# A change to a kernel

A Trainium2 kernel in raw Bass. Each change is traced through the code before it is run; then its result is given, and at the end why.

## The inputs

From the reference program:

~~~python
D_MODEL = 1024
BATCH = 1
SEQ = 256
DEPTH = 2
CHUNK = 64
MEM_LEN = 256
Q_BLOCK = 128
RMS_EPS = 1e-6
NEG_INF = -1e30
FOX_HEAD_DIM = 64
FOX_HEADS = (D_MODEL // 2) // FOX_HEAD_DIM
DIFF_QK_DIM = 64
DIFF_V_DIM = 2 * DIFF_QK_DIM
DIFF_HEADS = (D_MODEL // 2) // DIFF_V_DIM
ATTN_IN_WIDTH = 3 * FOX_HEADS * FOX_HEAD_DIM + FOX_HEADS + DIFF_HEADS * (4 * DIFF_QK_DIM + DIFF_V_DIM)
MLSTM_HEADS = 4
MLSTM_V_DIM = D_MODEL // MLSTM_HEADS
MLSTM_QK_DIM = MLSTM_V_DIM // 2
MLSTM_CONV = 4
MLSTM_IN_WIDTH = 2 * MLSTM_HEADS * MLSTM_QK_DIM + 2 * MLSTM_HEADS * MLSTM_V_DIM + 2 * MLSTM_HEADS
XATTN_HEADS = 4
XATTN_HEAD_DIM = D_MODEL // XATTN_HEADS
D_FF = 256 * math.ceil(8 * D_MODEL / 3 / 256)
FFN_CONV = 3
N_EVEN = (DEPTH + 1) // 2
N_ODD = DEPTH // 2
GRID_W = 64
CTX_LEN = 256
ROPE_BASE = 10000.0
EPS = 1e-6
MLA_HEADS = 8
MLA_NOPE = 64
MLA_ROPE = 32
MLA_QK = MLA_NOPE + MLA_ROPE
MLA_V = 64
MLA_Q_RANK = 384
MLA_KV_RANK = 256
GQA_HEADS = 8
GQA_KV_HEADS = 2
def setup_inputs(seed=0):
    out = dict(first_inputs(seed))
    for name, value in second_inputs(seed + 1).items():
        if name != "x":
            out[name + "_2"] = value
    return out
def setup_inputs(seed=0):
    import zlib
    import numpy as np
    out = dict(_drawn_inputs(seed))
    spreads = {}
    factors = {'mix_norm': 2.738,
     'xattn_norm': 8.0,
     'mem_norm': 8.0,
     'ffn_norm': 3.289,
     'diff_lk1': 8.0,
     'diff_lq2': 8.0,
     'diff_subln': 5.982,
     'mlstm_b_i': 64.0,
     'mlstm_head_norm': 8.0,
     'ffn_conv_b': 3.367,
     'final_norm': 2.994,
     'ctx_2': 3.317,
     'b_mod_2': 4.074,
     'g_norm1_2': 8.0,
     'g_norm2_2': 6.572,
     'g_cq_2': 8.0,
     'g_ckv_2': 8.0,
     'g_qn_mla_2': 8.0,
     'g_kn_mla_2': 8.0,
     'g_qn_gqa_2': 8.0,
     'g_kn_gqa_2': 8.0,
     'conv_b_2': 8.0}
    for name, (base, spread) in spreads.items():
        noise = np.random.default_rng([zlib.crc32(name.encode()), seed]).standard_normal(out[name].shape)
        drawn = base * np.exp(spread * noise) if base else spread * noise
        out[name] = __import__('jax').numpy.asarray(drawn.astype(out[name].dtype))
    for name, factor in factors.items():
        out[name] = (out[name] * factor).astype(out[name].dtype)
    return out
~~~

## The kernel

This version passes the check below. Parts that the changes do not touch are left out, as marked.

~~~python
from contextlib import ExitStack
import numpy as np
import concourse.bass as bass
from concourse import mybir
F32 = mybir.dt.float32
ALU = mybir.AluOpType
ACT = mybir.ActivationFunctionType
AX_X = mybir.AxisListType.X
P = 128
D = 1024
DK = D // P
T = 256
# ... lines 13 to 18 left out
RING = 4
LAG = 3
LAMBDA_INIT = 0.2
# ... lines 22 to 83 left out
def small_columns():
    sizes = {"ones": 2 * P, "eps": 8}
# ... lines 86 to 89 left out
    sizes["first"] = 0
# ... lines 91 to 97 left out
    sizes["subln"] = 1
# ... lines 99 to 127 left out
EPS_OF = {"plain": 0, "subln": 1, "q_mla": 2, "q_gqa": 3, "one": 4}
SUBLN_SCALE = 1.0 / (1.0 - LAMBDA_INIT) ** 2
MLA_QK = 96
GQA = 64
EPS_VALUE = {"plain": EPS, "subln": EPS * SUBLN_SCALE, "q_mla": EPS * MLA_QK, "q_gqa": EPS * GQA, "one": 1.0}
class Counts:
# ... lines 134 to 136 left out
    def tick(self, sem, *label):
        self.value[sem] = self.value.get(sem, 0) + 1
        assert label not in self.found, label
        self.found[label] = (sem, self.value[sem], 0)
        if self.open is not None:
            self.open.append(label)
        return self.handles[sem], 1
# ... lines 144 to 148 left out
    def of(self, *label, turn=0, back=0):
        if self.known is None:
            return self.handles["tensor_done"], 1
        sem, value, per_turn = self.known[label]
        return self.handles[sem], value + (turn - back) * per_turn if per_turn else value
    def loop(self, eng, start, turns):
        return Loop(self, eng, start, turns)
class Loop:
# ... lines 157 to 159 left out
        self.before = dict(self.c.value)
# ... lines 161 to 163 left out
    def __exit__(self, *a):
        self.fori.__exit__(*a)
        c = self.c
        per = {s: v - self.before.get(s, 0) for s, v in c.value.items()}
# ... lines 168 to 173 left out
def two_blocks(nc, x_in, mem_in, ctx_in, small_in, weights_in, mod_in, out, known):
# ... lines 175 to 179 left out
    with ExitStack() as ctx:
# ... lines 181 to 188 left out
        tick, of = C.tick, C.of
        TD, SD, VD, GD = "tensor_done", "scalar_done", "vector_done", "gpsimd_done"
# ... lines 191 to 193 left out
        SQ = sb("SQ", [P, DK, 2 * T])
# ... lines 195 to 197 left out
        PTR = sb("probs_t", [P, 2, 512])
        RT = sb("rms", [P, 2, 512])
        W8 = PTR[0:8, 0, :]
# ... lines 201 to 207 left out
        PS = ctx.enter_context(nc.psum_tensor("PS", [P, 8, 512], F32))
# ... lines 209 to 214 left out
        MEM = SQ[:, :, T:2 * T]
# ... lines 216 to 222 left out
        OG = area(12288, DK, T)
# ... lines 224 to 237 left out
        OF = SQ[:, 0:4, :]
# ... lines 239 to 243 left out
        def sm(name, parts=P, first=0):
            a, n = cols[name]
            return small[first:parts, a:a + n]
# ... lines 247 to 250 left out
        def eps_col(kind, lo=0, hi=P):
            return col("eps", EPS_OF[kind], lo, hi)
# ... lines 253 to 283 left out
        def tensor_norm(pe, s, units):
            for u, un in enumerate(units):
                bank = 6 + u % 2
                claim(pe, bank)
                last = len(un["pieces"]) - 1
                pieces = [0, last] if last else [0]
                n = sum(len(un["pieces"][j][2]) for j in pieces)
                i = 0
                for j in pieces:
                    chunks = un["pieces"][j][2]
                    pe.wait_ge(*(of(s, "summed", u, last - 1) if j == 0 and last > 1 else of(s, "sq", u, j)))
                    for chunk in chunks:
                        mm = pe.matmul(PS[0:un["parts"], bank, 0:un["n"]], un["ones"], chunk,
                                       start=i == 0, stop=i == n - 1)
                        i += 1
                mm.then_inc(*tick(TD, s, "ms", u))
                lend(bank, (s, "w", u))
        def scalar_norm(act, s, units, after=()):
            for label in after:
                act.wait_ge(*of(*label))
            def squares(u):
                un = units[u]
                if u >= un["ring"]:
                    act.wait_ge(*of(s, "rstd", u - un["ring"]))
                for j, (src, sq, _) in enumerate(un["pieces"]):
                    for label in un["ready"][j]:
                        act.wait_ge(*of(*label))
                    act.activation(sq, src, ACT.Square).then_inc(*tick(SD, s, "sq", u, j))
            def root(u):
                un = units[u]
                act.wait_ge(*of(s, "ms", u))
                if u >= 2:
                    act.wait_ge(*of(s, "rstd_used", u - 2))
                bank = 6 + u % 2
                act.activation(RT[0:un["parts"], u % 2, 0:un["n"]], PS[0:un["parts"], bank, 0:un["n"]], ACT.Sqrt,
                               bias=eps_col(un["eps"], 0, un["parts"]), scale=un["scale"])\
                    .then_inc(*tick(SD, s, "rt", u))
            def shifts(u):
                for j, (o, _, _, shift, _) in enumerate(units[u]["outs"]):
                    if shift is not None:
                        act.wait_ge(*of(s, "scaled", u, j))
                        act.activation(o, o, ACT.Identity, bias=shift).then_inc(*tick(SD, s, "out", u, j))
            for u in range(len(units) + 1):
                if u < len(units):
                    squares(u)
                if u >= 1:
                    root(u - 1)
                    shifts(u - 1)
        def gpsimd_norm(pool, s, units):
            for u, un in enumerate(units):
                total = un["pieces"][0][1]
                for j in range(1, len(un["pieces"]) - 1):
                    pool.wait_ge(*(of(s, "sq", u, j)))
                    if j > 1:
                        pool.wait_ge(*of(s, "summed", u, j - 1))
                    pool.tensor_tensor(total, total, un["pieces"][j][1], ALU.add)\
# ... lines 340 to 346 stand in the diff
                refine(dve, s, u, r, w, PS[0:un["parts"], 6 + u % 2, 0:un["n"]], un)
                dve.wait_ge(*of(s, "rstd", u))
                for j, (o, src, gain, shift, c) in enumerate(un["outs"]):
                    op = dve.scalar_tensor_tensor(out=o, in0=src, scalar=gain, in1=r[:, c], op0=ALU.mult,
                                                  op1=ALU.mult)
                    op.then_inc(*tick(VD, s, "scaled" if shift is not None else "out", u, j))
                C.found[(s, "rstd_used", u)] = C.found[(s, "scaled" if shift is not None else "out", u, j)]
        def add_head_norm(s, groups):
            flat = [(g, i, u) for g, gr in enumerate(groups) for i, u in enumerate(gr["units"])]
            first = [sum(len(gr["units"]) for gr in groups[:g]) for g in range(len(groups))]
            R = RT[0:8]
            def pick(gr, i, parts):
                if gr.get("halves"):
                    return sm("pick_halves")[0:parts, 6 - 2 * i:14 - 2 * i]
                return sm("pick")[0:parts, 7 - i:15 - i]
            def tensor(pe):
                for g in range(len(groups) + 1):
                    if g < len(groups):
                        gr = groups[g]
                        claim(pe, 6 + g % 2)
                        last = len(gr["units"]) - 1
                        for i, (ap, _, _) in enumerate(gr["units"]):
                            u = first[g] + i
                            pe.wait_ge(*of(s, "sq", u))
                            parts = ap.shape[0]
                            mm = pe.matmul(PS[0:8, 6 + g % 2, 0:gr["n"]], pick(gr, i, parts),
                                           SQ[0:parts, u % 8, 0:gr["n"]], start=i == 0, stop=i == last)
                            mm.then_inc(*tick(TD, s, "ms_part", u))
                        lend(6 + g % 2, (s, "w", g))
                    if g >= 1:
                        gr = groups[g - 1]
                        pe.wait_ge(*of(s, "rstd", g - 1))
                        for i, (ap, _, _) in enumerate(gr["units"]):
                            u = first[g - 1] + i
                            bank = u % 6
                            claim(pe, bank)
                            parts = ap.shape[0]
                            lhs = sm("select")[0:8, 2 * i * P + 64:2 * i * P + 64 + P] if gr.get("halves") \
                                else select[0:8, i, 0:parts]
                            pe.matmul(PS[0:parts, bank, 0:gr["n"]], lhs, R[:, (g - 1) % 2, 0:gr["n"]], start=True,
                                      stop=True).then_inc(*tick(TD, s, "spread", u))
                            lend(bank, (s, "out", u))
            def scalar(act):
                def root(g):
                    gr = groups[g]
                    act.wait_ge(*of(s, "ms_part", first[g] + len(gr["units"]) - 1))
                    if g >= 2:
                        act.wait_ge(*of(s, "spread", first[g - 1] - 1))
                    act.activation(R[:, g % 2, 0:gr["n"]], PS[0:8, 6 + g % 2, 0:gr["n"]], ACT.Sqrt,
                                   bias=eps_col(gr["eps"], 0, 8), scale=gr["scale"]).then_inc(*tick(SD, s, "rt", g))
                for g in range(len(groups) + 1):
                    if g < len(groups):
                        for i, (ap, _, ready) in enumerate(groups[g]["units"]):
                            u = first[g] + i
                            for label in ready:
                                act.wait_ge(*of(*label))
                            if u >= 8:
                                act.wait_ge(*of(s, "ms_part", u - 8))
                            act.activation(SQ[0:ap.shape[0], u % 8, 0:groups[g]["n"]], ap, ACT.Square)\
                                .then_inc(*tick(SD, s, "sq", u))
                        root(g)
# ... lines 408 to 414 stand in the diff
                    for i, (ap, gain, _) in enumerate(gr["units"]):
                        u = first[g] + i
                        dve.wait_ge(*of(s, "spread", u))
                        dve.scalar_tensor_tensor(out=ap, in0=ap, scalar=gain,
                                                 in1=PS[0:ap.shape[0], u % 6, 0:gr["n"]], op0=ALU.mult,
                                                 op1=ALU.mult).then_inc(*tick(VD, s, "out", u))
            add(tensor=tensor, scalar=scalar, vector=vector)
# ... lines 422 to 435 stand in the diff
            c0 = segs[0] * T
            per = 2 if len(segs) == 1 else 1
            pieces = [(src[:, m:m + per, c0:c0 + n], SQ[:, m:m + per, c0:c0 + n],
                       [SQ[:, i, c0:c0 + n] for i in range(m, m + per)]) for m in range(0, DK, per)]
            outs = [(dst[:, m, seg[g]], src[:, m, seg[g]], gain(m, g), shift(m, g) if shift else None,
                     slice(g * T - c0, g * T - c0 + T)) for m in range(DK) for g in segs]
            return [dict(pieces=pieces, parts=P, ones=ones, n=n, scale=1.0 / D, eps="plain", outs=outs,
                         ready=ready, ring=2)]
        def tensor_linear(pe, s, jobs):
            for j, job in enumerate(jobs):
                claim(pe, job["bank"])
                last = len(job["groups"]) - 1
                for i, (o, terms) in enumerate(job["groups"]):
                    for k, (lhs, rhs, label) in enumerate(terms):
                        if label is not None and j == 0 and i == 0:
                            pe.wait_ge(*of(*label))
                        for need in job.get("needs", {}).get((i, k), []):
                            pe.wait_ge(*of(*need))
                        if isinstance(lhs, int):
                            t = next_tiles(pe)
                            l, r = t[:, 0:lhs], rhs
                        elif isinstance(rhs, int):
                            if rhs == 0:
                                r = slots[Stream.slab % 2][:, (Stream.tile - 4) * P:Stream.tile * P]
                            else:
# ... lines 461 to 472 left out
                        elif streams and not job.get("again"):
                            used(mm)
                lend(job["bank"], *[(s, "read", j, r) for r in range(len(job["reads"]))])
        def reads_linear(eng, sem, which, s, jobs):
            for j, job in enumerate(jobs):
                waited = False
                for r, (w, op) in enumerate(job["reads"]):
                    if w != which:
                        continue
                    if not waited:
                        eng.wait_ge(*of(s, "job", j))
                        for label in job.get("after", []):
# ... lines 485 to 513 left out
        def tensor_up(pe, s, norm, segs):
            n = T * len(segs)
            mod = int(s[1]) if s[0] == "a" else None
            ring = 4 if n == T else 2
# ... lines 518 to 524 left out
            def pair(p, turn, slot, tile, landed):
                if tile == 0:
                    pe.wait_ge(sems[f"landed{slot}"], landed)
                if turn is not None and p < ring:
                    pe.wait_ge(*of(s, "conv", PAIRS - ring + p, turn=turn, back=1))
                elif turn is not None:
                    pe.wait_ge(*of(s, "conv", p - ring, turn=turn))
                else:
                    j, t = pair_turn(p - ring)
                    pe.wait_ge(*of(s, "conv", j, turn=t))
                i = p % ring
# ... lines 536 to 565 left out
            for p in range(FM - ring, FM):
                i = p % ring
                for b in ([i] if n == T else [2 * i, 2 * i + 1]):
                    lend(b, (s, "conv", p) if p >= PAIRS * TURNS else (s, "conv_last", p))
        def up_buffers(p, n, ring):
            i = p % ring
# ... lines 572 to 579 left out
        def up_steps(eng, body, after=None):
# ... lines 581 to 598 left out
        def scalar_up(act, s, block, segs):
            n, taps, centre = conv_spec(block, segs)
            ring = 4 if n == T else 2
            def body(p, turn, m):
                ps, hb = up_buffers(p, n, ring)
                act.wait_ge(*here(s, "pair", p, turn))
                act.wait_ge(*earlier(s, "h", p, turn, 2))
                for half in range(2):
                    act.activation(hb[:, half, :], ps[:, half, :], ACT.Identity, bias=conv_col(s, m, half, 3),
                                   scale=conv_col(s, m, half, centre)).then_inc(*tick(SD, s, "bias", p, half))
                act.wait_ge(*here(s, "conv", p, turn))
                act.activation(hb[:, 0, :], hb[:, 0, :], ACT.Gelu_apprx_tanh if block == "a" else ACT.Silu)\
                    .then_inc(*tick(SD, s, "act", p))
            up_steps(act, body)
        def vector_up(dve, s, block, segs):
            n, taps, centre = conv_spec(block, segs)
            ring = 4 if n == T else 2
            def shifted(ap, lo, hi):
                return ap.rearrange("p (g t) -> p g t", t=T)[:, :, lo:hi]
            def body(p, turn, m):
                ps, hb = up_buffers(p, n, ring)
                for t, (c, d) in enumerate(taps):
                    for half in range(2):
                        if t == 0:
                            dve.wait_ge(*of(s, "bias", p, 1, turn=turn if turn is not None else 0))
# ... lines 624 to 627 left out
                        op = dve.scalar_tensor_tensor(
                            out=o, in0=shifted(ps[:, half, :], lo + d, hi + d), scalar=conv_col(s, m, half, c),
                            in1=o, op0=ALU.mult, op1=ALU.add)
# ... lines 631 to 643 left out
            for p in range(FM - ring, PAIRS * TURNS):
                sem, v, per = C.found[(s, "conv", p % PAIRS)]
                C.found[(s, "conv_last", p)] = (sem, v + per * (TURNS - 1), 0)
        def gpsimd_up(pool, s, segs):
            n = T * len(segs)
            def body(p, turn, m):
# ... lines 650 to 652 left out
                pool.tensor_tensor(dst, hb[:, 0, :], hb[:, 1, :], ALU.mult).then_inc(*tick(GD, s, "h", p))
            up_steps(pool, body)
        SBANK, TBANK, OBANK = 0, 3, 5
        def tensor_attention(pe, s, units, ready=()):
            for label in ready:
                pe.wait_ge(*of(*label))
            def scores(u):
# ... lines 660 to 662 left out
                for label in un.get("ready", []):
# ... lines 664 to 682 left out
            def values(u):
# ... lines 684 to 688 left out
                for r0, r1, c0, c1, v, t0, a, z in un["values"]:
                    mm = pe.matmul(PS[r0:r1, bank, c0:c1], v, PTR[:, u % 2, t0:t0 + c1 - c0],
# ... lines 691 to 701 left out
        def scalar_attention(act, s, units):
            def exps(u):
# ... lines 704 to 706 left out
                if un["kind"] == "mlstm":
                    for i, (c0, c1, _) in enumerate(un["rows"]):
                        op = act.activation(pr[:, c0:c1], pr[:, c0:c1], ACT.Exp, bias=un["bias"][i])
                    op.then_inc(*tick(SD, s, "exp", u))
# ... lines 711 to 715 left out
                for i, (c0, c1, _) in enumerate(un["rows"]):
                    op = act.activation(pr[:, c0:c1], src[:, c0:c1], ACT.Exp, bias=st_min[:, u % RING, i:i + 1],
                                        scale=-1.0, accum_out=st_sum[:, u % RING, i:i + 1])
                op.then_inc(*tick(SD, s, "exp", u))
                if src is not pr:
                    C.found[(s, "scores_read", u)] = C.found[(s, "exp", u)]
            def output(u):
                un = units[u]
                if un["out_last"]:
                    act.wait_ge(*of(s, "values", u))
                    act.activation(un["dst"], un["src"](PS[:, OBANK + un["out"] % 2, :]), ACT.Copy)\
                        .then_inc(*tick(SD, s, "out", un["out"]))
# ... lines 728 to 732 left out
        def vector_attention(dve, s, units):
# ... lines 734 to 761 left out
            def recip(u):
# ... lines 763 to 768 left out
                if un["kind"] == "mlstm":
                    pr = PR[:, u % RING, :]
                    bank = PS[:, SBANK + u % 3, :]
                    for i, (c0, c1, _) in enumerate(un["rows"]):
                        op = dve.tensor_tensor_reduce(pr[:, c0:c1], bank[:, c0:c1], pr[:, c0:c1], 1.0, 0.0,
                                                      ALU.mult, ALU.add, sums[:, i:i + 1])
                    op.then_inc(*tick(VD, s, "scores_read", u))
                    dve.wait_ge(*of(s, "scores_read", u))
                    dve.scalar_tensor_tensor(out=sums, in0=sums, scalar=-1.0, in1=sums, op0=ALU.mult,
# ... lines 778 to 781 left out
                dve.reciprocal(rec, sums).then_inc(*tick(VD, s, "rec", u))
                if un["kind"] == "minus_lambda":
                    dve.wait_ge(*of(s, "rec", u))
                    dve.tensor_scalar(rec, rec, tiny[:, 8:9], None, ALU.mult).then_inc(*tick(VD, s, "rec2", u))
            def copy_t(u):
# ... lines 787 to 791 left out
                dve.tensor_copy(PTR[:, u % 2, 0:n], PS[:, TBANK + u % 2, 0:n])\
# ... lines 793 to 800 left out
        def gpsimd_attention(pool, s, units):
            for u, un in enumerate(units):
                pool.wait_ge(*of(s, "rec2" if un["kind"] == "minus_lambda" else "rec", u))
                for i, (c0, c1, _) in enumerate(un["rows"]):
                    pr = PR[:, u % RING, c0:c1]
                    op = pool.tensor_scalar(pr, pr, st_rec[:, u % RING, i:i + 1], None, ALU.mult)
                op.then_inc(*tick(GD, s, "probs", u))
        def feature_jobs(rhs, ready, n_tiles, reads, k_tiles=DK, segs=(0,), bank0=0, width=P, j0=0):
# ... lines 809 to 811 left out
            for j in range(n_tiles // per):
                bank = (bank0 + j) % 4
                groups = [(PS[0:width, bank, i * n:(i + 1) * n], [(width, rhs(k), ready(k)) for k in range(k_tiles)])
# ... lines 815 to 829 left out
        def tensor_tokens(pe, s, lhs, token_tiles, k_tiles, halves, bank0, cols_n=512, ready=None):
            for h in range(halves):
                base_slab, base_tile = Stream.slab, Stream.tile
                for t in range(token_tiles):
# ... lines 834 to 836 left out
                    for k in range(k_tiles):
                        if ready and h == 0 and t == 0:
                            pe.wait_ge(*of(*ready(k)))
# ... lines 840 to 851 left out
        def reads_tokens(act, s, dsts, bank0, cols_n=512):
            for j, dst in enumerate(dsts):
                act.wait_ge(*of(s, "tok", j))
                act.activation(dst, PS[:, (bank0 + j) % 4, 0:cols_n], ACT.Copy).then_inc(*tick(SD, s, "tokread", j))
        prog = {"tensor": [], "scalar": [], "vector": [], "gpsimd": []}
        def add(**parts):
            for e, f in parts.items():
                prog[e].append(f)
        def add_norm(s, units, after=()):
            add(tensor=lambda pe: tensor_norm(pe, s, units), scalar=lambda a: scalar_norm(a, s, units, after),
                vector=lambda d: vector_norm(d, s, units), gpsimd=lambda p: gpsimd_norm(p, s, units))
        def add_linear(s, jobs):
            add(tensor=lambda pe: tensor_linear(pe, s, jobs),
                scalar=lambda a: reads_linear(a, SD, "scalar", s, jobs),
                vector=lambda d: reads_linear(d, VD, "vector", s, jobs))
        def add_tokens(s, lhs, token_tiles, k_tiles, halves, bank0, dsts, cols_n=512, ready=None):
            add(tensor=lambda pe: tensor_tokens(pe, s, lhs, token_tiles, k_tiles, halves, bank0, cols_n, ready),
                scalar=lambda a: reads_tokens(a, s, dsts, bank0, cols_n))
        def add_attention(s, units, ready=()):
            add(tensor=lambda pe: tensor_attention(pe, s, units, ready),
# ... lines 872 to 881 left out
        def add_out(s, rhs, ready, k_tiles, segs, gate=None, needs=None):
            def reads(j, bank):
# ... lines 884 to 889 left out
                for i in range(per):
                    for g in segs:
                        m = j * per + i
                        src = PS[:, bank, (i * T if per == 2 else g * T):][:, 0:T]
                        out.append(("vector", lambda e, m=m, g=g, src=src: e.scalar_tensor_tensor(
                            out=X[:, m, seg[g]], in0=src, scalar=gate(m, g), in1=X[:, m, seg[g]],
                            op0=ALU.mult, op1=ALU.add)))
                return out
            jobs = feature_jobs(rhs, ready or (lambda k: None), DK, reads, k_tiles=k_tiles, segs=segs)
# ... lines 899 to 908 left out
        def attention_unit(kind, scores, rows_, blocks, values, out_, first, last, dst, src, **more):
            return dict(kind=kind, scores=scores, rows=rows_, blocks=blocks, values=values, out=out_,
                        out_first=first, out_last=last, dst=dst, src=src, **more)
# ... lines 912 to 948 left out
        def cross_units():
            units = []
            for h in range(4):
# ... lines 952 to 960 left out
                units.append(attention_unit("plain", sc, [(0, T, None), (T, 2 * T, None)], FULL_BLOCKS, vals, h,
# ... lines 962 to 964 left out
        def lstm_units():
            units = []
            for h in range(4):
# ... lines 968 to 977 left out
                bias = [tiny[:, 16 + 4 * i + h:17 + 4 * i + h] for i in range(2)]
                floor = tiny[:, 24 + h:24 + h + 5:4]
                units.append(attention_unit("mlstm", sc, tri_rows("mask_decay"), TRI_BLOCKS, vals, h, True, True,
                                            O1[:, 2 * h:2 * h + 2, :],
                                            lambda b: b.rearrange("p (i t) -> p i t", i=2),
                                            decay=dec, bias=bias, floor=floor))
# ... lines 984 to 986 left out
        def vector_start(dve):
# ... lines 988 to 990 left out
            dve.tensor_tensor(tiny[:, 0:2], small[:, a:a + 2], small[:, a + 2:a + 4], ALU.mult)\
                .then_inc(*tick(VD, "lambda", "products"))
            for l in range(2):
                for i, n in enumerate(("qn_mla", "qn_gqa")):
                    dve.tensor_scalar(tiny[:, 40 + 2 * l + i:41 + 2 * l + i], col(f"g_{n}{l}"), -1.0, None,
                                      ALU.mult).then_inc(*tick(VD, "neg_gain", l, i))
# ... lines 997 to 1000 left out
            dve.tensor_scalar(tiny[:, 8:9], tiny[:, 4:5], -LAMBDA_INIT, None, ALU.add)\
                .then_inc(*tick(VD, "lambda", "ready"))
# ... lines 1003 to 1008 left out
        def scalar_start(act):
            act.wait_ge(sems["loaded_rest"], 16)
            act.wait_ge(*of("lambda", "sums"))
            act.activation(tiny[:, 2:4], PS[:, 5, 0:2], ACT.Exp).then_inc(*tick(SD, "lambda", "exps"))
            act.wait_ge(*of("zeros"))
            act.activation(SC[:, :, 0:2], sm("c").rearrange("p (k g) -> p k g", g=2), ACT.Silu)\
                .then_inc(*tick(SD, "silu_c"))
        add(scalar=first_columns, vector=first_columns, tensor=first_columns)
        def add_modulation(l):
# ... lines 1018 to 1028 left out
            def vector(dve):
                for r in range(MOD_GROUPS // 2):
                    dve.wait_ge(*of(s, "modcols", r))
                    for a in range(2):
                        q = 2 * r + a
                        src = PS[:, 4 + r % 2, a * T:(a + 1) * T].rearrange("p (h j c) -> p h j c", h=2, j=4)
                        bias = sm(f"b_mod{l}")[:, 8 * q:8 * q + 8].rearrange("p (j h) -> p h j", h=2)
                        for g in range(2):
                            dst = MOD[:, l, 8 * q:8 * q + 8, g].rearrange("p (j h) -> p h j", h=2)
                            op = dve.tensor_tensor(dst, src[:, :, :, g], bias, ALU.add)
                    op.then_inc(*tick(VD, s, "modbias", r))
                dve.wait_ge(*of(s, "modbias", MOD_GROUPS // 2 - 1))
                for g in range(2):
                    for n in range(2):
                        op = dve.scalar_tensor_tensor(
                            out=GAIN[:, l, n, :, g], in0=MOD[:, l, 24 * n + 8:24 * n + 16, g], scalar=1.0,
                            in1=sm(f"g_norm{n + 1}{l}"), op0=ALU.add, op1=ALU.mult)
# ... lines 1046 to 1049 left out
        for l in range(2):
            s = f"memnorm{l}"
            add(scalar=lambda a: a.wait_ge(sems["loaded_mem"], 16))
            pieces = [(MEM[:, m:m + 2, :], SQ[:, m:m + 2, 0:T], [SQ[:, m, 0:T], SQ[:, m + 1, 0:T]])
                      for m in range(0, DK, 2)]
            un = dict(pieces=pieces, parts=P, ones=ones, n=T, scale=1.0 / D, eps="plain", ring=2,
                      ready=[[]] * 4,
# ... lines 1057 to 1070 left out
            ready = at_out(s, DK)
            xn = lambda k: XN[:, k, 0:T]
            if l == 0:
                fw = sm("fox_w").rearrange("p (k h) -> p k h", k=DK)
                gates = dict(bank=4, groups=[(PS[0:8, 4, 0:T], [(fw[:, k, :], xn(k), ready(k)) for k in range(DK)])],
                             reads=[("vector", lambda e: e.tensor_scalar(rows[0:8, 3, :], PS[0:8, 4, 0:T],
                                                                        col("fox_bf", 0, 0, 8), None, ALU.add))])
                add_linear("foxgate", [gates])
                add_log_sigmoid("fox", add, C, tick, of, rows, 8, 3, ("foxgate", "read", 0, 0), eps_col)
                def vector_fox_sum(dve):
                    dve.tensor_tensor_scan(rows[0:8, 0, :], select_ones(rows), rows[0:8, 3, :], 0.0, ALU.mult,
                                           ALU.add).then_inc(*tick(VD, "fox", "F"))
                    dve.wait_ge(*of("fox", "F"))
                    dve.tensor_scalar(rows[0:8, 1, :], rows[0:8, 0, :], -1.0, None, ALU.mult)\
                        .then_inc(*tick(VD, "fox", "minus_F"))
                def select_ones(_):
                    a = cols["ones"][0]
                    return small[0:8, a:a + T]
                add(vector=vector_fox_sum)
                def fox_reads(j, bank):
                    src = copies(None, bank)
                    kind, t = (j // 2) % 2, 2 * (j % 2) + 4 * (j // 4)
                    if kind == 0:
                        return [("scalar", act_op(Q1[:, t:t + 2, :], src, scale=-0.125))]
                    return [("vector", copy_op(K1[:, t:t + 2, :], src))]
                add_linear("foxin", feature_jobs(xn, lambda k: None, 16, fox_reads))
                add_tokens("foxin", lambda k, t: XN[:, k, t * P:(t + 1) * P], 2, DK, 2, 0,
                           [V1[:, t, h * 512:(h + 1) * 512] for h in range(2) for t in range(2)])
                add_attention("fox", fox_units(), [("fox", "minus_F"), ("lambda", "ready"), ("foxin", "read", 5, 0),
                                                   ("foxin", "read", 7, 0), ("foxin", "tokread", 3)])
                un = [dict(pieces=[(O1[:, 4 + h, :], SQ[:, h, 0:T], [SQ[:, h, 0:T]])], parts=P, ones=ones, n=T,
                           scale=SUBLN_SCALE / P, eps="subln", ring=4, ready=[[("fox", "out", 4 + h)]],
                           outs=[(O1[:, 4 + h, :], O1[:, 4 + h, :], col("subln"), None, slice(0, T))])
                      for h in range(4)]
                add_norm("subln", un)
                add_out("mixout0", lambda k: O1[:, k, :],
                        lambda k: ("fox", "out", 3) if k < 4 else ("subln", "out", k - 4, 0), DK, [0])
            else:
                lw = sm("lstm_w").rearrange("p (k h) -> p k h", k=DK)
                gates = dict(bank=4, groups=[(PS[0:4, 4, i * T:(i + 1) * T],
                                              [(lw[:, k, 4 * i:4 * i + 4], xn(k), ready(k)) for k in range(DK)])
                                             for i in range(2)],
                             reads=[("vector", lambda e: e.tensor_scalar(rows[0:4, 4, :], PS[0:4, 4, 0:T],
                                                                        col("lstm_bi", 0, 0, 4), None, ALU.add)),
                                    ("vector", lambda e: e.tensor_scalar(rows[0:4, 3, :], PS[0:4, 4, T:2 * T],
                                                                        col("lstm_bf", 0, 0, 4), None, ALU.add))])
                add_linear("lstmgate", [gates])
                add_log_sigmoid("lstm", add, C, tick, of, rows, 4, 3, ("lstmgate", "read", 0, 1), eps_col)
                def vector_lstm_rows(dve):
                    a = cols["ones"][0]
                    one = small[0:4, a:a + T]
                    r = lambda i: rows[0:4, i, :]
                    dve.tensor_tensor_scan(r(0), one, r(3), 0.0, ALU.mult, ALU.add).then_inc(*tick(VD, "lstm", "F"))
                    dve.wait_ge(*of("lstm", "F"))
                    dve.tensor_tensor(r(2), r(4), r(0), ALU.subtract).then_inc(*tick(VD, "lstm", "G"))
                    dve.wait_ge(*of("lstm", "G"))
                    dve.tensor_tensor_scan(r(5), one, r(2), 0.0, ALU.mult, ALU.max).then_inc(*tick(VD, "lstm", "M"))
                    dve.wait_ge(*of("lstm", "M"))
                    dve.scalar_tensor_tensor(out=r(6), in0=r(0), scalar=-1.0, in1=r(5), op0=ALU.mult,
                                             op1=ALU.subtract).then_inc(*tick(VD, "lstm", "minus_m"))
                    dve.tensor_scalar(r(5), r(5), -1.0, None, ALU.mult).then_inc(*tick(VD, "lstm", "minus_M"))
                    dve.wait_ge(*of("lstm", "columns"))
                    dve.tensor_copy(tiny[:, 16:32], PS[:, 5, 0:16]).then_inc(*tick(VD, "lstm", "columns_read"))
                def scalar_lstm_rows(act):
                    act.wait_ge(*of("lstm", "minus_m"))
                    act.activation(rows[0:4, 7, :], rows[0:4, 6, :], ACT.Exp).then_inc(*tick(SD, "lstm", "floor"))
# ... lines 1137 to 1151 left out
                def lstm_reads(j, bank):
                    out_ = []
                    for i in range(2):
                        m = 2 * j + i
                        dst = SQ[:, m, 0:T]
                        out_.append(("scalar", act_op(dst, PS[:, bank, i * T:(i + 1) * T], ACT.Copy,
                                                      scale=tap(m, 3))))
                    return out_
                jobs = feature_jobs(xn, lambda k: None, 8, lstm_reads)
                def vector_conv(dve):
                    for j in range(4):
                        bank = j % 4
                        dve.wait_ge(*of("lstmqk", "read", j, 1))
                        for c, d in ((2, 1), (1, 2), (0, 3)):
                            for i in range(2):
# ... lines 1167 to 1169 left out
                                o = SQ[:, m, d:T]
                                dve.scalar_tensor_tensor(out=o, in0=PS[:, bank, i * T:(i + 1) * T - d],
                                                         scalar=tap(m, c), in1=o, op0=ALU.mult, op1=ALU.add)\
                                    .then_inc(*tick(VD, "lstmconv", c, m))
                def tensor_qk(pe, jobs=jobs):
                    tensor_linear(pe, "lstmqk", jobs)
                    for j in range(4):
                        lend(j, ("lstmconv", 0, 2 * j + 1))
                    tensor_lstm_rows(pe)
                def scalar_silu(act):
                    for m in range(0, 8, 2):
                        act.wait_ge(*of("lstmconv", 0, m + 1))
                        dst = (Q1 if m < 4 else K1)[:, m % 4:m % 4 + 2, :]
                        act.activation(dst, SQ[:, m:m + 2, 0:T], ACT.Silu).then_inc(*tick(SD, "lstmsilu", m))
                def gpsimd_qscale(pool):
                    for m in range(0, 4, 2):
                        pool.wait_ge(*of("lstmsilu", m))
                        pool.tensor_scalar(Q1[:, m:m + 2, :], Q1[:, m:m + 2, :], float(P) ** -0.5, None, ALU.mult)\
                            .then_inc(*tick(GD, "lstmq", m))
                add(tensor=tensor_qk, scalar=lambda a, jobs=jobs: reads_linear(a, SD, "scalar", "lstmqk", jobs),
                    vector=vector_conv, gpsimd=gpsimd_qscale)
                add(scalar=scalar_silu)
                add_tokens("lstmin", lambda k, t: XN[:, k, t * P:(t + 1) * P], 2, DK, 2, 0,
                           [V1[:, t, h * 512:(h + 1) * 512] for h in range(2) for t in range(2)])
                add_linear("lstmog", feature_jobs(xn, lambda k: None, 8, lambda j, bank: [
                    ("scalar", act_op(OG[:, 2 * j:2 * j + 2, :], copies(None, bank), ACT.Sigmoid))]))
                add_attention("lstmatt", lstm_units(), [("lstm", "columns_read"), ("lstmsilu", 6), ("lstmq", 2),
                                                        ("lstmin", "tokread", 3)])
                un = [dict(pieces=[(O1[:, 2 * h:2 * h + 2, :], SQ[:, 2 * h:2 * h + 2, 0:T],
                                    [SQ[:, 2 * h, 0:T], SQ[:, 2 * h + 1, 0:T]])], parts=P, ones=ones, n=T,
                           scale=1.0 / 256, eps="plain", ring=4, ready=[[("lstmatt", "out", h)]],
                           outs=[(O1[:, 2 * h + i, :], O1[:, 2 * h + i, :], col("head_norm", 2 * h + i), None,
                                  slice(0, T)) for i in range(2)]) for h in range(4)]
                add_norm("headnorm", un)
                def gpsimd_gate(pool):
                    for h in range(4):
                        pool.wait_ge(*of("headnorm", "out", h, 1))
                        pool.wait_ge(*of("lstmog", "read", h, 0))
                        o = O1[:, 2 * h:2 * h + 2, :]
                        pool.tensor_tensor(o, o, OG[:, 2 * h:2 * h + 2, :], ALU.mult)\
                            .then_inc(*tick(GD, "lstmgated", h))
                add(gpsimd=gpsimd_gate)
                add_out("mixout1", lambda k: O1[:, k, :], lambda k: ("lstmgated", k // 2), DK, [0])
            s = f"xnorm{l}"
            add_norm(s, norm_x(s, X, XN, lambda m, g, l=l: col(f"xattn_norm{l}", m),
                               after_out(f"mixout{l}", [0], None), [0]))
            add_linear(f"xq{l}", feature_jobs(xn, at_out(s, DK), 8, lambda j, bank: [
                ("scalar", act_op(Q1[:, 2 * j:2 * j + 2, :], copies(None, bank), scale=-0.0625))]))
            add_attention(f"xatt{l}", cross_units(), [(f"xq{l}", "read", 3, 0), (f"memkv{l}", "read", 3, 0),
                                                      (f"memkv{l}", "tokread", 3)])
            add_out(f"xo{l}", lambda k: O1[:, k, :], lambda k, l=l: (f"xatt{l}", "out", k // 2), DK, [0])
            s = f"fnorm{l}"
            add_norm(s, norm_x(s, X, XN, lambda m, g, l=l: col(f"ffn_norm{l}", m),
                               after_out(f"xo{l}", [0], None), [0]))
            add_ffn(f"a{l}", "a", [0], lambda m, s=s: [(s, "out", 0, m)])
            add_modulation(l)
            prev_ready = after_out(f"da{l}", [0], None)
        add_norm("final", norm_x("final", X, X, lambda m, g: col("final_norm", m), prev_ready, [0]))
# ... lines 1228 to 1240 left out
        for l in range(2):
# ... lines 1242 to 1250 left out
            ready = lambda k, s=s: (s, "out", 0, 2 * k + 1)
# ... lines 1252 to 1259 left out
            jobs = feature_jobs(both, ready, 4, lambda j, bank: kv_reads(j, bank) or [], segs=[0, 1])
# ... lines 1261 to 1289 left out
            units = [dict(pieces=[(CKV, SQ[:, 0:2, :], [SQ[:, 0, :], SQ[:, 1, :]])], parts=P, ones=ones, n=512,
                          scale=1.0 / 256, eps="plain", ring=2, ready=[[(f"kv{l}", "read", 1, 0)]],
                          outs=[(CKV[:, i, :], CKV[:, i, :], col(f"g_ckv{l}", i), None, slice(0, 512))
                                for i in range(2)]),
                     dict(pieces=[(CQ[:, :, 0:nq], SQ[:, 2:5, 0:nq], [SQ[:, i, 0:nq] for i in (2, 3, 4)])], parts=P,
                          ones=ones, n=nq, scale=1.0 / 384, eps="plain", ring=2,
                          ready=[[q_read(0), q_read(1), q_read(2)]],
# ... lines 1297 to 1329 left out
            def scalar_low(act, s=s, nq=nq):
                for m in range(1, 4, 2):
                    act.wait_ge(*of(s, "k", m))
                    for i in range(2):
                        act.activation(KA[0:64, 2 * m + i, :], PS[64 * i:64 * i + 64, m, :], ACT.Copy)\
                            .then_inc(*tick(SD, s, "kread", 2 * m + i))
                reads_tokens(act, s, [VA[:, t, :] for t in range(4)], 0)
                for h in range(1, 8, 2):
                    act.wait_ge(*of(s, "q", h))
                    act.activation(QM[0:96, h, 0:nq], PS[0:96, h % 4, 0:nq], ACT.Copy)\
                        .then_inc(*tick(SD, s, "qread", h))
# ... lines 1341 to 1353 left out
            groups = [
                dict(n=512, scale=1.0 / 96, eps="plain", units=[
                    (KA[0:96, h, :], kn, [(s, "kread", h), (f"kv{l}", "read", 2, h)]) for h in range(8)]),
                dict(n=nq, scale=1.0, eps="q_mla", units=[
                    (QM[0:96, h, 0:nq], qn, [(s, "qread", h)]) for h in range(8)]),
                dict(n=512, scale=1.0 / 64, eps="plain", halves=True, units=[
                    (KG, kg, [(f"kv{l}", "read", 3, 0)])]),
                dict(n=nq, scale=1.0, eps="q_gqa", halves=True, units=[
# ... lines 1362 to 1366 left out
            TMP = SQ
# ... lines 1368 to 1374 left out
            def gpsimd_rope(pool, ro=ro, s=s):
                for u, (ap, r0, r1, rot, cs, sn) in enumerate(ro):
# ... lines 1377 to 1379 left out
                    pool.tensor_tensor(ap[r0:r1, 0:T], ap[r0:r1, 0:T], cs[r0:r1, :], ALU.mult)\
                        .then_inc(*tick(GD, s, "cos", u))
            def vector_rope(dve, u, ro=ro, s=s):
                if u < len(ro):
# ... lines 1384 to 1387 left out
                    dve.tensor_tensor(TMP[r0:r1, 4 + u % 4, 0:T], PS[r0:r1, u % 4, 0:T], sn[r0:r1, :], ALU.mult)\
# ... lines 1389 to 1423 left out
            def scalar_four(act, s4=s4, fu=fu):
                for u, (g, g4) in enumerate(fu):
# ... lines 1426 to 1428 left out
                    act.activation(AB[:, u % 2, :, :], PS[:, 4 + u % 2, :].rearrange("p (l e) -> p l e", l=2),
                                   ACT.Copy).then_inc(*tick(SD, s4, "ab", u))
# ... lines 1431 to 1448 left out
            for fam in range(2):
                for t in range(4):
                    heads = [2 * t, 2 * t + 1] if fam == 0 else [t, t + 4]
                    for g in segs:
                        for i, h in enumerate(heads):
# ... lines 1454 to 1461 left out
                            if g == 0:
                                for qt in range(2):
# ... lines 1464 to 1466 left out
                                    units.append(attention_unit(
                                        "plain", sc, [(0, 512, None)], [(b * P, b * P) for b in range(4)], vals,
                                        n_out, i == 0 and qt == 0, i == 1 and qt == 1, dst, lambda b: b[:, 0:T]))
                            else:
# ... lines 1471 to 1473 left out
                                units.append(attention_unit(
                                    "plain", sc, [(0, T, None), (T, 2 * T, None)], FULL_BLOCKS, vals, n_out,
# ... lines 1476 to 1506 left out
            def scalar_merge(act, s=s, nq=nq, gate_ps=gate_ps, wide=wide):
                for u in range(len(steps)):
# ... lines 1509 to 1511 left out
                    act.activation(GT[:, u % 3, 0:nq], gate_ps(u), ACT.Sigmoid).then_inc(*tick(SD, s, "sig", u))
            def vector_merge(dve, s=s, nq=nq, branch_ps=branch_ps):
                for u, (m, b) in enumerate(steps):
# ... lines 1515 to 1517 left out
                    dve.tensor_tensor(dst, GT[:, u % 3, 0:nq], branch_ps(u), ALU.mult)\
# ... lines 1519 to 1554 left out
        def _(sp):
            sp.dma_start(MEM, mem_in.rearrange("p (k t) -> p k t", t=T)).then_inc(sems["loaded_mem"], 16)
            first = cols["first"][0]
            sp.dma_start(small[:, 0:first], small_in[:, 0:first]).then_inc(sems["loaded_small"], 16)
# ... lines 1559 to 1576 left out
            while g < len(table):
                stage = table[g][0]
                if g == 1:
                    sp.dma_start(small[:, first:], small_in[:, first:]).then_inc(sems["loaded_rest"], 16)
# ... lines 1581 to 1634 left out
def add_log_sigmoid(s, add, C, tick, of, rows, n, r, ready, eps_col):
    def vector_part(dve):
        dve.wait_ge(*of(*ready))
        z = rows[0:n, r, :]
        dve.scalar_tensor_tensor(out=rows[0:n, 6, :], in0=z, scalar=-1.0, in1=z, op0=ALU.mult, op1=ALU.min)\
# ... lines 1640 to 1644 left out
    def scalar_part(act):
# ... lines 1646 to 1648 left out
        act.activation(rows[0:n, 7, :], rows[0:n, 7, :], ACT.Ln, bias=eps_col("one", 0, n))\
            .then_inc(*tick("scalar_done", s, "ln"))
    add(vector=vector_part, scalar=scalar_part)
# ... lines 1652 to 1686 left out
def rope_tables(rot_dim):
# ... lines 1688 to 1690 left out
    inv = (np.float32(10000.0) ** (-np.arange(n_f, dtype=np.float32) / np.float32(n_f))).astype(np.float32)
    ang = np.concatenate([row[:, None] * inv, colm[:, None] * inv], axis=-1).astype(np.float32)
# ... lines 1693 to 1700 left out
def small_array(inp):
# ... lines 1702 to 1718 left out
    put("subln", inp["diff_subln"][0][:, None])
# ... lines 1720 to 1775 left out
    put("eps", e)
# ... lines 1777 to 1798 left out
~~~

## The check

Each version is built for the chip and then run in the instruction-level simulator with its race detector on. The run must end, and the outputs must be finite and agree with the reference within bounds. A version can fail by a data race, a semaphore race, a deadlock, NaN or inf, wrong values, a read of memory that it has not written, or a refusal by the build. The simulator fills memory that was never written with NaN and refuses most reads of bytes that still belong to an earlier tile.

## Change 1, to the kernel above

~~~diff
--- before.py
+++ after.py
@@ -340,7 +340,7 @@
                         .then_inc(*tick(GD, s, "summed", u, j))
         def vector_norm(dve, s, units):
             for u, un in enumerate(units):
-                dve.wait_ge(*of(s, "rt", u))
+                dve.wait_ge(*of(s, "ms", u))
                 r = RT[0:un["parts"], u % 2, :]
                 r = r[:, 0:un["n"]]
                 w = un["pieces"][0][2][0]
@@ -408,7 +408,7 @@
             def vector(dve):
                 for g, gr in enumerate(groups):
                     r, w = R[:, g % 2, 0:gr["n"]], W8[:, 0:gr["n"]]
-                    dve.wait_ge(*of(s, "rt", g))
+                    dve.wait_ge(*of(s, "ms_part", first[g] + len(gr["units"]) - 1))
                     if g:
                         dve.wait_ge(*of(s, "rstd", g - 1))
                     refine(dve, s, g, r, w, PS[0:8, 6 + g % 2, 0:gr["n"]], gr)
@@ -422,14 +422,16 @@
         def refine(dve, s, u, r, w, mean, un):
             dve.tensor_scalar(w, mean, un["scale"], EPS_VALUE[un["eps"]], ALU.mult, ALU.add)\
                 .then_inc(*tick(VD, s, "w", u))
-            dve.reciprocal(r, r).then_inc(*tick(VD, s, "rsqrt", u))
-            dve.wait_ge(*of(s, "rsqrt", u))
-            dve.scalar_tensor_tensor(out=w, in0=w, scalar=-0.5, in1=r, op0=ALU.mult, op1=ALU.mult)\
-                .then_inc(*tick(VD, s, "wr", u))
-            dve.wait_ge(*of(s, "wr", u))
-            dve.tensor_tensor(w, w, r, ALU.mult).then_inc(*tick(VD, s, "wrr", u))
-            dve.wait_ge(*of(s, "wrr", u))
-            dve.scalar_tensor_tensor(out=r, in0=w, scalar=1.5, in1=r, op0=ALU.add, op1=ALU.mult)\
+            dve.wait_ge(*of(s, "w", u))
+            dve.reciprocal(w, w).then_inc(*tick(VD, s, "1/w", u))
+            dve.wait_ge(*of(s, "1/w", u))
+            dve.wait_ge(*of(s, "rt", u))
+            dve.tensor_tensor(w, w, r, ALU.mult).then_inc(*tick(VD, s, "t", u))
+            dve.wait_ge(*of(s, "t", u))
+            dve.scalar_tensor_tensor(out=r, in0=r, scalar=-0.5, in1=w, op0=ALU.mult, op1=ALU.mult)\
+                .then_inc(*tick(VD, s, "rt_t", u))
+            dve.wait_ge(*of(s, "rt_t", u))
+            dve.scalar_tensor_tensor(out=r, in0=r, scalar=1.5, in1=w, op0=ALU.add, op1=ALU.mult)\
                 .then_inc(*tick(VD, s, "rstd", u))
         def norm_x(s, src, dst, gain, ready, segs, shift=None, scale=1.0):
             n = T * len(segs)
~~~

### Trace

1. The diff, hunk by hunk.
 - `vector_norm`: the first vector wait for unit u moves from `(s, "rt", u)` on the scalar semaphore to `(s, "ms", u)` on the tensor semaphore. It guards PSUM bank 6 + u%2, `RT[:, u % 2]` and w, the unit's first SQ chunk.
 - `add_head_norm` `vector`: the same move, from `(s, "rt", g)` to the last `ms_part` of group g. It touches bank 6 + g%2, R and W8 (which is `PTR[0:8, 0, :]`).
 - `refine`: five vector instructions become six. `rsqrt`, `wr` and `wrr` go; `1/w`, `t` and `rt_t` come. The wait on `rt` now stands after the reciprocal of w.

2. Arithmetic. Let v = mean*scale + eps and r ≈ sqrt(v). The first instruction gives w = v, then w = 1/v, then w = w*r = r/v = t. Then r = r * -0.5 * t = -0.5 r²/v, and last r = (r + 1.5) * t. With y = r/v, v*y² equals r²/v, so this is y(1.5 - 0.5 v y²), the Newton step for 1/sqrt(v). With r = 2 and v = 4: w = 0.25, t = 0.5, r = -0.5, result 1.0 * 0.5 = 0.5. The values are right. The reciprocal is of v, which is positive through eps.

3. Waits inside `refine`. w is written and ticked `w`, and `dve.wait_ge(*of(s, "w", u))` stands before the reciprocal. `1/w` is awaited before the product, `t` before `rt_t`, and `rt_t` before `rstd`. Every read after write on the vector engine has its semaphore, which the Trainium skill asks for on that engine. r is first read in the product, after `dve.wait_ge(*of(s, "rt", u))`, so ACT's Sqrt has written it. Closed.

4. Is w free at `ms`? In `tensor_norm`, `mm.then_inc(*tick(TD, s, "ms", u))` is on the last matmul of the unit, and the skill says matmuls complete in program order, so every chunk has been read. Pool's additions were waited for by `summed`. In a norm with more units than its ring, the next squares into that slot would wait on `rstd` of u - ring. In the head norm, W8 for g = 1 is written after `dve.wait_ge(*of(s, "rstd", g - 1))`. For g = 0 the earlier PTR readers are attention matmuls, issued before these matmuls on the same in-order engine. Closed.

5. Is r safe against ACT? `root(u)` at u = 2 overwrites `RT[:, 0]` and waits on `rstd_used` of unit 0. Vector's work on unit 0 precedes that tick. In the head norm, `root(2)` waits on a `spread` of group 0's or a later unit, issued after `rstd` 0. Closed.

6. Is the mean's bank shared by two engines at once? For u = 0 in any norm, say `subln`: tensor writes bank 6 and ticks `ms` 0. ACT has `act.wait_ge(*of(s, "ms", u))` and then `act.activation(RT[...], PS[0:un["parts"], bank, 0:un["n"]], ACT.Sqrt, ...)` with bank = 6: a ScalarE read of partitions 0 to 127 of bank 6. Vector now has `dve.wait_ge(*of(s, "ms", u))` and then `refine(..., PS[0:un["parts"], 6 + u % 2, 0:un["n"]], un)`, whose first instruction is `dve.tensor_scalar(w, mean, ...)`: a VectorE read of the same partitions, bank and columns.
 Both are let go by the same increment. The vector wait on `rt` now comes two instructions after this read, and ACT never waits on `w`. Nothing orders the two.

7. Could another wait order them by chance? For u = 0 ACT does `squares(1)` before `root(0)`. For u = 1 vector finishes unit 0 first, while ACT may be at `root(1)` or still at `squares(2)`. Neither sequence puts a wait between `root(u)` and vector's `w` of the same u. With one unit, as in `norm_x`, ACT does `squares(0)` and `root(0)` with nothing else in between, and vector waits on `ms` 0 alone; the two start practically together. Before the change, vector's wait on `rt` u put its read after the Sqrt. The open pair is in every norm, from the first one run, which a `memnorm0` unit or another early norm supplies.

8. Is a read beside a read harmless? The PSUM page of the Trainium skill says otherwise: two engines on one bank × 32-partition quadrant collide, ScalarE read with VectorE read included, the error is raised and colliding readers mostly get wrong data. The surrounding code keeps to that: `vector_up` waits on `(s, "bias", p, 1)` before it touches either half of the pair, and `scalar_low` takes whole odd banks m. The check names a PSUM bank conflict among its data races. The suspicion stands.

9. The head norm. `root(g)` waits on `ms_part` of the last unit of g and reads `PS[0:8, 6 + g % 2]`. Vector now waits on the same label and reads the same eight partitions of that bank. For g = 0 nothing else stands between. For g = 1 vector also waits on `rstd` 0, which orders it after `root(0)` only. The same collision.

10. Who may refill the bank? `lend(bank, (s, "w", u))` hands it on at `w`, which used to imply that the Sqrt had finished and now does not. Within a norm, the matmul of u + 2 also waits on `sq` of u + 2, ticked by ACT on the same semaphore after `rt` u, since `squares(u + 2)` is issued after `root(u)` and ACT is strict FIFO. At u = 2 this covers bank 6. In the head norm, tensor waits on `rstd` of g - 1 before group g + 1, so bank reuse is covered. A later stage that waits on the norm's outputs is covered through `rstd`. The body of `claim` and some later users of banks 6 and 7 are left out, so nothing more is concluded there.

11. Labels and legality. `tick` asserts that a label is new; `1/w` and `rt_t` are distinctive, while any other `(s, "t", u)` would be in lines left out. No printed line waits on `rsqrt`, `wr` or `wrr`. The operands of the new instructions are all in SBUF from partition 0 and in the same shapes as before; only the first instruction has a PSUM input, and only one. No cycle appears: `rt` depends on `ms` and on vector work of u - 2, never on `w` of u. No deadlock follows.

12. Weighing. The arithmetic, the SBUF ordering and the semaphores hold. What does not is the pair of reads on bank 6 + u%2, by ScalarE for the Sqrt and by VectorE for w, both released by one `ms` increment and overlapping from the first norm on. The remaining doubt is whether the detector counts two reads of one bank as a conflict; the skill's rule and the check's wording say it should. The forecast is a data race in the form of a PSUM bank conflict.

Verdict before the run: it fails with a data race (chance of passing: 27 in 100).

### Result

The version failed with a data race.

~~~text
PsumBankConflict: PSUM bank conflict (core 0): Activation READ(PS) and the earlier DVE READ(PS) both use PSUM bank 6, partitions 0-31, and nothing orders them: the earlier instruction is DVE instruction #1 and engine Activation is only synchronized with DVE instructions through #0.
Prior Instruction I-8179 : DVE TensorScalarPtr wait:S[tensor_done]>=1 out=[dt.float32@SQ_set:[[4096, 128], [1, 256]]] in=[dt.float32@PS_set+3072:[[4096, 128], [1, 256]], 0.0009765625, 0.000001] op0=AluOpType.mult reverse0=False op1=AluOpType.add reverse1=False apply_transpose=False is_tensor_scalar_addr=False is_scalar_tensor_tensor=False is_tensor_tensor_scan=False negate_second_output=False  update:S[vector_done]++1
Current Instruction I-6107 : ACT Activation wait:S[tensor_done]>=1 out=[dt.float32@rms_set:[[1024, 128], [1, 256]]] in=[dt.float32@PS_set+3072:[[4096, 128], [1, 256]], dt.float32@small_set+256:[[5375, 128], [1, 1]], 0.0009765625, 0] func=ActivationFunctionType.Sqrt  update:S[scalar_done]++1
Prior Instruction Traceback:
  File
~~~

## Trying a fix

Step 6 found it: `TensorScalarPtr` is DVE's `w`, `ACT Activation` the Sqrt; both read `PS_set+3072` (6 * 512), bank 6, after `tensor_done>=1`. Step 9 is the twin. The Sqrt must await `w`; then, against step 10, banks must be lent until `rt`.

~~~diff
--- before.py
+++ after.py
@@ -298,5 +298,5 @@
                         i += 1
                 mm.then_inc(*tick(TD, s, "ms", u))
-                lend(bank, (s, "w", u))
+                lend(bank, (s, "rt", u))
         def scalar_norm(act, s, units, after=()):
             for label in after:
@@ -312,5 +312,5 @@
             def root(u):
                 un = units[u]
-                act.wait_ge(*of(s, "ms", u))
+                act.wait_ge(*of(s, "w", u))
                 if u >= 2:
                     act.wait_ge(*of(s, "rstd_used", u - 2))
@@ -373,5 +373,5 @@
                                            SQ[0:parts, u % 8, 0:gr["n"]], start=i == 0, stop=i == last)
                             mm.then_inc(*tick(TD, s, "ms_part", u))
-                        lend(6 + g % 2, (s, "w", g))
+                        lend(6 + g % 2, (s, "rt", g))
                     if g >= 1:
                         gr = groups[g - 1]
@@ -390,5 +390,5 @@
                 def root(g):
                     gr = groups[g]
-                    act.wait_ge(*of(s, "ms_part", first[g] + len(gr["units"]) - 1))
+                    act.wait_ge(*of(s, "w", g))
                     if g >= 2:
                         act.wait_ge(*of(s, "spread", first[g - 1] - 1))
~~~

The order becomes matmul, `w`, Sqrt, next owner, while the reciprocal of w still needs no `rt`. The new risk is deadlock: ACT now waits on vector's `w`, which follows vector's earlier units. Those need only earlier roots and squares issued before this root, so the printed stages close no cycle. Stage order in left-out lines, and users of banks 6 and 7 there, keep some doubt. Chance of passing: 88 in 100.

The patched version passed the check.

The pass confirms that Sqrt after `w` satisfies the check; the patched version was not run on a chip. The patch cures the fault but gives up Sqrt beside the mean's read, and `root` also queues behind vector's earlier units. "banks must be lent until `rt`" is too strong: step 10 covers reuse inside a norm, so the need for the `lend` hunks, which were not tested alone, rests on left-out users. "need only earlier roots and squares" is false: head-norm vector work also awaits tensor's `spread`.

## Why change 1 failed

The deciding rule comes from the message and from the Trainium skill's PSUM page, which agree: ScalarE and VectorE on one bank × quadrant collide, reads against reads included. Before the change, `dve.wait_ge(*of(s, "rt", u))` and its twin in the head norm put vector's read after the Sqrt. By that page a chip would be harmed where the reads overlap, with `PSUM_COLLISION` raised and colliding readers mostly getting wrong data.

The trace in hindsight. The forecast was right. Step 6 decided it, and step 8 supplied the rule that reads collide with reads. Two statements on the side are false. Step 1 says that five vector instructions become six, but the diff prints five before and five after: three labels go and three come. Step 8 says that the check names a PSUM bank conflict among its data races, and step 12 leans on the check's wording, but the printed check names only a data race. Neither changes the forecast. The result settles the doubt left in step 12, whether the detector counts two reads of one bank as a conflict: it does. The collision in the head norm, step 9, follows from the printed lines, but the failing run stopped before showing it; the patched version orders that pair too, through the wait on `w` in `root(g)`. Steps 10 and 11 marked what rests on left-out lines (`claim`, later bank users, other labels).

To carry over. When a wait is moved earlier so that one engine's PSUM read no longer follows another engine's, check every access by another engine to that bank and quadrant that no wait now orders against it: a VectorE read beside a ScalarE read is a conflict even though neither writes.
